# A change to a kernel

A Trainium2 kernel in Tile for eight cores. Each change is traced through the code before it is run; then its result is given, and at the end why.

## The inputs

From the reference program:

~~~python
D_MODEL = 1024
BATCH = 1
SEQ = 1024
DEPTH = 1
N_MEM = 256
DN_HEADS = 4
DN_HEAD_DIM = 128
DN_CONV = 4
DN_CHUNK = 64
SA_HEADS = 4
SA_HEAD_DIM = 64
SA_KV_RANK = 128
IDX_HEADS = 8
IDX_DIM = 64
IDX_TOPK_MAX = 256
QBLOCK = 128
MEM_HEADS = 4
MEM_HEAD_DIM = 64
DN_WIDTH = DN_HEADS * DN_HEAD_DIM
SA_WIDTH = SA_HEADS * SA_HEAD_DIM
MEM_WIDTH = MEM_HEADS * MEM_HEAD_DIM
MIX_WIDTH = DN_WIDTH + SA_WIDTH + MEM_WIDTH
IN_SPLITS = (
    DN_WIDTH, DN_WIDTH, DN_WIDTH, DN_WIDTH, DN_HEADS, DN_HEADS,
    SA_WIDTH, SA_KV_RANK, SA_WIDTH, IDX_HEADS * IDX_DIM, IDX_DIM, IDX_HEADS,
    MEM_WIDTH, MEM_WIDTH,
)
IN_WIDTH = sum(IN_SPLITS)
DEEPNORM_ALPHA = (2.0 * DEPTH) ** 0.25
DEEPNORM_BETA = (8.0 * DEPTH) ** -0.25
LN_EPS = 1e-5
RMS_EPS = 1e-6
kernel_name = 'hybrid_deltanet_dsa_memory_deepnorm'
_drawn_inputs = setup_float32
def setup_float32(seed: int = 0) -> dict:
    key = jax.random.key(0)
    ks = jax.random.split(key, 14)
    nrm = jax.random.normal
    x = nrm(ks[0], (BATCH, SEQ, D_MODEL), jnp.float32)
    mem = nrm(ks[1], (BATCH, N_MEM, D_MODEL), jnp.float32)
    w_in = nrm(ks[2], (DEPTH, D_MODEL, IN_WIDTH), jnp.float32) * D_MODEL ** -0.5
    v0 = 2 * DN_WIDTH
    w_in = w_in.at[:, :, v0:v0 + DN_WIDTH].multiply(DEEPNORM_BETA)
    conv_w = nrm(ks[3], (DEPTH, DN_CONV, 3 * DN_WIDTH), jnp.float32) * DN_CONV ** -0.5
    dn_a_log = jnp.log(jax.random.uniform(ks[4], (DEPTH, DN_HEADS), jnp.float32, 1.0, 16.0))
    dt = jnp.exp(jax.random.uniform(ks[5], (DEPTH, DN_HEADS), jnp.float32,
                                    float(np.log(1e-3)), float(np.log(1e-1))))
    dn_dt_bias = dt + jnp.log(-jnp.expm1(-dt))
    dn_norm_w = 1.0 + 0.02 * nrm(ks[6], (DEPTH, DN_HEAD_DIM), jnp.float32)
    kv_norm_w = 1.0 + 0.02 * nrm(ks[7], (DEPTH, SA_KV_RANK), jnp.float32)
    w_uk = nrm(ks[8], (DEPTH, SA_HEADS, SA_KV_RANK, SA_HEAD_DIM), jnp.float32) * SA_KV_RANK ** -0.5
    w_uv = nrm(ks[9], (DEPTH, SA_HEADS, SA_KV_RANK, SA_HEAD_DIM), jnp.float32) * (SA_KV_RANK ** -0.5 * DEEPNORM_BETA)
    w_mem_kv = nrm(ks[10], (DEPTH, D_MODEL, 2 * MEM_WIDTH), jnp.float32) * D_MODEL ** -0.5
    w_mem_kv = w_mem_kv.at[:, :, MEM_WIDTH:].multiply(DEEPNORM_BETA)
    w_out = nrm(ks[11], (DEPTH, MIX_WIDTH, D_MODEL), jnp.float32) * (MIX_WIDTH ** -0.5 * DEEPNORM_BETA)
    ln_g = 1.0 + 0.02 * nrm(ks[12], (DEPTH, D_MODEL), jnp.float32)
    ln_b = 0.02 * nrm(ks[13], (DEPTH, D_MODEL), jnp.float32)
    return {'x': x, 'mem': mem, 'w_in': w_in, 'conv_w': conv_w, 'dn_a_log': dn_a_log,
            'dn_dt_bias': dn_dt_bias, 'dn_norm_w': dn_norm_w, 'kv_norm_w': kv_norm_w,
            'w_uk': w_uk, 'w_uv': w_uv, 'w_mem_kv': w_mem_kv, 'w_out': w_out,
            'ln_g': ln_g, 'ln_b': ln_b}
def setup_float32(seed=0):
    import zlib
    import numpy as np
    out = dict(_drawn_inputs(seed))
    spreads = {}
    factors = {'mem': 6.608,
     'dn_a_log': 2.915,
     'dn_norm_w': 59.472,
     'kv_norm_w': 26.665,
     'w_uk': 2.796,
     'w_mem_kv': 5.886,
     'ln_g': 8.359,
     'ln_b': 7.939}
    for name, (base, spread) in spreads.items():
        noise = np.random.default_rng([zlib.crc32(name.encode()), seed]).standard_normal(out[name].shape)
        drawn = base * np.exp(spread * noise) if base else spread * noise
        out[name] = __import__('jax').numpy.asarray(drawn.astype(out[name].dtype))
    for name, factor in factors.items():
        out[name] = (out[name] * factor).astype(out[name].dtype)
    return out
def setup_inputs():
    return {k: jnp.asarray(v).astype(jnp.bfloat16) for k, v in setup_float32(0).items()}
~~~

## The kernel

This version passes the check below. Parts that the changes do not touch are left out, as marked.

~~~python
import math
import ml_dtypes
import numpy as np
import concourse.bass as bass
from concourse import mybir
from concourse.libnrt import PhysicalAddress, get_dma_mask_from_physical, logical_to_physical_core_id
F32 = mybir.dt.float32
BF = mybir.dt.bfloat16
FP16 = mybir.dt.float16
A = mybir.AluOpType
AF = mybir.ActivationFunctionType
AX = mybir.AxisListType
GROUPS = [list(range(8))]
ALPHA = 2.0 ** 0.25
NIT = 11
BIS_MID = 3.0
SHIFT = 2.0 ** -10
COARSE = range(1, 9)
def input_shard_spec():
    return {}
def _consts():
    i = np.arange(128)
    ident = np.eye(128, dtype=np.float32)
# ... lines 24 to 61 left out
def kernel(tc, ins, outs):
    nc = tc.nc
    V, S, G, T = nc.vector, nc.scalar, nc.gpsimd, nc.tensor
# ... lines 65 to 76 left out
    def mm(tile, out_ap, lhsT, rhs, start=True, stop=True):
        ins_ = T.matmul(out_ap, lhsT=lhsT, rhs=rhs, start=start, stop=stop)
        _chain(tile, ins_)
        return ins_
    def tr(tile, out_ap, in_ap, ident):
        ins_ = T.transpose(out_ap, in_ap, ident)
        _chain(tile, ins_)
        return ins_
    NOSYNC = mybir.DependencyInfo(mybir.DependencyClass.NoSync, mybir.DependencyReason.DATA)
    SYNC = mybir.DependencyInfo(mybir.DependencyClass.Sync, mybir.DependencyReason.DATA)
    def after(a, b, kind=NOSYNC):
        tc.add_manual_dep(a.ins, b.ins.name, kind, reason="order")
    phase = {"pre": None, "members": []}
    def new_phase(name):
        pre = S.preload_act_table_set(name)
        for m in phase["members"]:
            after(pre, m)
        phase["pre"], phase["members"] = pre, []
    def act(out_ap, in_ap, func, **kw):
        ins_ = S.activation(out_ap, in_ap, func, **kw)
        if func in (AF.Ln, AF.Tanh):
            after(ins_, phase["pre"])
            phase["members"].append(ins_)
        return ins_
    def _chain(tile, ins_):
        prev = last.get(id(tile))
        if prev is not None:
            tc.add_manual_dep(
                ins_.ins, prev[1].ins.name,
                mybir.DependencyInfo(mybir.DependencyClass.NoSync, mybir.DependencyReason.DATA),
                reason="order in bank",
            )
        last[id(tile)] = (tile, ins_)
    with tc.sbuf_pool(name="sb", bufs=1) as sb, tc.psum_pool(name="pp", bufs=1) as pp:
        def st(shape, dt, name):
            return sb.tile(shape, dt, name=name)
        def ps(dt=F32, cols=None):
            cols = cols or (512 if dt == F32 else 1024)
            return pp.tile([128, cols], dt, name="ps", tag="ps", bufs=3)
        def qs(dt=F32):
            return pp.tile([128, 512 if dt == F32 else 1024], dt, name="qs", tag="qs", bufs=1)
        def big():
            return pp.tile([128, 1024], F32, name="big", tag="big", bufs=1)
# ... lines 120 to 125 left out
        xh = sb.tile([128, 4, 1024], BF, name="xh", tag="B8a", bufs=1)
        xhalo = st([3, 1024], BF, "xhalo")
        win = w_in[0].rearrange("(kt p) n -> p kt n", p=128)
        wkw = st([128, 8, 72], BF, "wkw")
# ... lines 130 to 133 left out
        wqi = sb.tile([128, 8, 512], BF, name="wqi", tag="B8b", bufs=1)
        nc.sync.dma_start(wqi[:], win[:, :, 2696:3208])
        mem = sb.tile([128, 2, 1024], BF, name="mem", tag="B4m", bufs=1)
# ... lines 137 to 152 left out
        ident = cb[:, 0:128]
# ... lines 154 to 159 left out
        ident16 = st([128, 128], FP16, "ident16")
# ... lines 161 to 165 left out
        G.memset(wukT[:], 0.0)
        pay1 = st([128, 256], FP16, "pay1")
        all1 = st([128, 8, 256], FP16, "all1")
        with tc.manual_schedule(engines={mybir.EngineType.PE, mybir.EngineType.DVE, mybir.EngineType.Activation}):
            xoT = st([128, 8, 128], BF, "xoT")
            for e in range(2):
                p = ps(BF)
                for kt in range(4):
                    tr(p, p[:, kt * 128 : kt * 128 + 128], xo[:, (4 * e + kt) * 128 : (4 * e + kt) * 128 + 128], ident)
                (S.copy if e else V.tensor_copy)(xoT[:, 4 * e : 4 * e + 4, :], p[:, 0:512].rearrange("p (a b) -> p a b", a=4))
            payk = st([128, 128], FP16, "payk")
            allk = st([128, 8, 128], FP16, "allk")
            pk = ps()
            for e in range(2):
                for kt in range(8):
                    mm(pk, pk[64 * e : 64 * e + 64, 0:128], wkw[:, kt, 0:64], xoT[:, kt, :], kt == 0, kt == 7)
            i_payk = V.tensor_copy(payk[:], pk[:, 0:128])
            with tc.collective(replica_groups=GROUPS, shared_outs=[allk[:]], sems=1, stream="ag1") as cc:
                cc.remote_dma_broadcast_einops(allk[:], payk[:], remote_sem=cc.sems[0], repeat="R p f -> S p R f")
# ... lines 185 to 190 left out
            for kt in range(8):
                mm(p, p[:, 0:8], xoT[:, kt, :], wkw[:, kt, 64:72], kt == 0, kt == 7)
            S.copy(wcol[:], p[:, 0:8])
            dgs = st([128, 8, 128], FP16, "dgs")
            for j in range(8):
                V.tensor_scalar(dgs[:, j, :], ident16[:], wcol[:, j : j + 1], None, op0=A.mult)
            for u in range(2):
                p = ps()
# ... lines 199 to 204 left out
            memT = sb.tile([128, 8, 256], BF, name="memT", tag="B4c", bufs=1)
            def mem_t(t):
                p = ps(BF) if t else qs(BF)
                for kt in range(8):
                    tr(p, p[:, kt * 128 : kt * 128 + 128], mem[:, t, kt * 128 : kt * 128 + 128], ident)
                V.tensor_copy(memT[:, :, t * 128 : t * 128 + 128], p[:].rearrange("p (a b) -> p a b", a=8))
            late = []
            def ld(out_ap, in_ap):
                i_ = nc.sync.dma_start(out_ap, in_ap)
                late.append(i_)
                after(i_, i_tick, SYNC)
                if len(late) > 1:
                    after(i_, late[-2])
            ld(xh[:, 2:4, :], xhv[:, 2:4, :])
            ld(xhalo[:], x[0, bass.ds(half * 509, 3), :])
            wdn = sb.tile([128, 8, 4, 128], BF, name="wdn", tag="B8c", bufs=1)
            def load_wdn(b):
                ld(wdn[:, :, b, :], w_in[0][:, bass.ds(h * 128 + 512 * b, 128)].rearrange("(kt p) n -> p kt n", p=128))
# ... lines 223 to 227 left out
            cmk = sb.tile([128, 1024], BF, name="cmk", tag="B2c", bufs=1)
# ... lines 229 to 251 left out
            wom = sb.tile([128, 2, 1024], BF, name="wom", tag="B8a", bufs=1)
            ld(wom[:], ins["w_out"][0, 768:1024, :].rearrange("(kt p) n -> p kt n", p=128))
            xTh = [sb.tile([128, 4, 512], BF, name="xT%d" % e, tag="B4x%d" % e, bufs=1) for e in range(2)]
            def xt(kt, sl=slice(0, 512)):
                return xTh[kt // 4][:, kt % 4, sl]
            xhT = st([128, 8, 4], BF, "xhT")
            wb2 = st([128, 8, 2], BF, "wb2")
            def x_part(t):
                for e in range(2):
                    p = ps(BF)
                    for kt in range(4):
                        tr(p, p[:, kt * 128 : kt * 128 + 128], xh[:, t, (4 * e + kt) * 128 : (4 * e + kt) * 128 + 128], ident)
                    (S.copy if e else V.tensor_copy)(xTh[e][:, :, t * 128 : t * 128 + 128], p[:, 0:512].rearrange("p (a b) -> p a b", a=4))
            def x_halo():
                p = ps(BF)
                for kt in range(8):
                    tr(p, p[:, kt * 4 : kt * 4 + 3], xhalo[:, kt * 128 : kt * 128 + 128], ident[0:3, 0:3])
                V.tensor_copy(xhT[:, :, 0:3], p[:, 0:32].rearrange("p (a b) -> p a b", a=8)[:, :, 0:3])
# ... lines 270 to 272 left out
            def gate_mm():
                gp = gt["p"] = ps()
                for n in range(4):
                    for kt in range(8):
                        mm(gp, gp[:, 2 * n : 2 * n + 2], xt(kt, slice(n * 128, n * 128 + 128)), wb2[:, kt, :], kt == 0, kt == 7)
                graw = gt["raw"] = st([128, 4, 2], F32, "graw")
                S.copy(graw[:], gp[:, 0:8].rearrange("p (a b) -> p a b", a=4))
# ... lines 280 to 284 left out
            def gate_tanh():
                act(g4[:, 0, :], gt["raw"][:, :, 0:1].rearrange("p a o -> p (a o)"), AF.Tanh, scale=0.5)
                G.tensor_scalar(btok[:], g4[:, 0, :], 1.0, 0.5, op0=A.add, op1=A.mult)
            beta = st([128, 512], BF, "beta")
            def gate_beta():
                p = ps()
                for n in range(4):
                    mm(p, p[:, n * 128 : n * 128 + 128], btok[:, n : n + 1].to_broadcast([128, 128]), ident)
                S.copy(beta[:], p[:])
            ga = g4[:, 5, :]
            def hs_prep():
                V.tensor_copy(hs[:, 0:3], hsc[:, 0:3])
                act(nA[:], hs[:, 1:2], AF.Exp)
                V.tensor_scalar(nwh[:], hs[:, 2:3], 0.5, None, op0=A.mult)
            def gate_soft():
                araw = gt["raw"][:, :, 1:2].rearrange("p a o -> p (a o)")
                act(g4[:, 1, :], araw, AF.Abs, bias=hs[:, 0:1])
                act(g4[:, 2, :], g4[:, 1, :], AF.Exp, scale=-1.0)
                act(g4[:, 3, :], g4[:, 2, :], AF.Ln, bias=col(2))
                G.tensor_scalar(g4[:, 4, :], araw, hs[:, 0:1], 0.0, op0=A.add, op1=A.max)
                G.tensor_tensor(g4[:, 4, :], g4[:, 4, :], g4[:, 3, :], op=A.add)
                G.tensor_scalar(ga, g4[:, 4, :], nA[:], -1.0, op0=A.mult, op1=A.mult)
            gcol = st([128, 4], F32, "gcol")
            E = st([128, 512], BF, "E")
# ... lines 309 to 312 left out
            def gate_cum():
                pcum = ps()
                mm(pcum, pcum[:, 0:4], triu, ga)
                S.copy(gcol[:], pcum[:, 0:4])
                grep = gt["rep"] = ps()
                for n in range(4):
                    mm(grep, grep[:, n * 128 : n * 128 + 128], g4[:, 5, n : n + 1].to_broadcast([128, 128]), triu)
            def gate_dec():
                grep = gt["rep"]
                dif = sb.tile([128, 512], F32, name="dif", tag="T2", bufs=6)
# ... lines 323 to 338 left out
            kqp = {}
            def kq_proj(b, part=None):
                if part in (None, 0):
                    kqp[b] = ps()
                p = kqp[b]
                for kt in range(8) if part is None else range(4 * part, 4 * part + 4):
                    mm(p, p[:], wdn[:, kt, b, :], xt(kt), kt == 0, kt == 7)
                if part in (None, 1):
                    S.copy(hp[:, b, 3:515], p[:])
            def kq_halo(bs, ring=ps):
                p = ring()
                for b in bs:
                    for kt in range(8):
                        mm(p, p[:, 4 * b : 4 * b + 3], wdn[:, kt, b, :], xhT[:, kt, 0:3], kt == 0, kt == 7)
                n0, n1 = bs[0], bs[-1] + 1
                src = p[:, 4 * n0 : 4 * n1].rearrange("p (a b) -> p a b", b=4)[:, :, 0:3]
                if n0 == 2:
                    S.activation(hp[:, n0:n1, 0:3], src, AF.Copy, scale=halfc)
                else:
                    V.tensor_scalar(hp[:, n0:n1, 0:3], src, halfc, None, op0=A.mult)
            cvp, cth = {}, {}
            def kq_conv_mm(b):
                py = cvp[b] = ps()
                for j in range(4):
                    mm(py, py[:], cd[:, b * 4 + j, :], hp[:, b, j : j + 512], j == 0, j == 3)
            def kq_conv_th(b):
                th = cth[b] = sb.tile([128, 512], F32, name="th", tag="T2", bufs=6)
                act(th[:], cvp[b][:], AF.Tanh, scale=0.5)
            def kq_x2(b):
                x2[b] = st([128, 512], BF, "x2%d" % b)
                V.scalar_tensor_tensor(x2[b][:], cth[b][:], 1.0, cvp[b][:], op0=A.add, op1=A.mult)
            sc = big()
            rls = {}
            def S_(i):
                j, c = i // 2, i % 2
                p = pa.tile([128, 512], F32, name="lg", tag="lg%d" % (i % 3), bufs=1) if i % 3 else qs()
                T.matmul(p[:].rearrange("p (a b) -> p a b", a=4), lhsT=qiT[j % 2][:, j // 2, :], rhs=allk[:, 4 * c : 4 * c + 4, :], start=True, stop=True)
                rl = rls[i] = sb.tile([128, 512], FP16, name="rl", tag="rl", bufs=4)
                if c == 0:
                    S.activation(rl[:], p[:], AF.Relu)
                else:
                    V.tensor_scalar(rl[:], p[:], 0.0, None, op0=A.max)
            def A_(i):
                j, c = i // 2, i % 2
                T.matmul(sc[:, 512 * c : 512 * c + 512], lhsT=dgs[:, j, :], rhs=rls[i][:], start=j == 0, stop=j == 7)
            xn = {}
            pn = {}
            def rstd(key, sq, mul, add):
                p = ps()
                for n in range(4):
                    mm(p, p[:, n : n + 1], sq[:, n * 128 : n * 128 + 128], ones[:, 0:1])
                r4 = st([128, 4], F32, "r4%s" % key)
                rb4 = pn[key] = st([128, 4], BF, "rb4%s" % key)
                if key == "o":
                    act(r4[:], p[:, 0:4], AF.Identity, scale=mul, bias=col(3))
                else:
                    V.tensor_scalar(r4[:], p[:, 0:4], mul, add, op0=A.mult, op1=A.add)
                G.tensor_tensor(rb4[:], r4[:], col(6).to_broadcast([128, 4]), op=A.pow)
            def rep_row(rb4):
                p = ps()
                for n in range(4):
                    mm(p, p[:, n * 128 : n * 128 + 128], rb4[:, n : n + 1].to_broadcast([128, 128]), ident)
                return p
            def norm_a(b):
                sq = sb.tile([128, 512], BF, name="sq", tag="sq", bufs=2)
                V.tensor_tensor(sq[:], x2[b][:], x2[b][:], op=A.mult)
                if b == 1:
                    rstd(b, sq, 1.0, 4e-6)
                else:
                    rstd(b, sq, 128.0, 128 * 4e-6)
            def norm_b(b):
                p = rep_row(pn[b])
                xn[b] = st([128, 512], BF, "xn%d" % b)
                if b == 0:
                    rp = sb.tile([128, 512], BF, name="sq", tag="sq", bufs=2)
                    S.copy(rp[:], p[:])
                    G.tensor_tensor(xn[b][:], x2[b][:], rp[:], op=A.mult)
                    return
                V.tensor_tensor(xn[b][:], x2[b][:], p[:], op=A.mult)
# ... lines 418 to 420 left out
            def ck_a():
                pc_ = ckp[0] = qs()
                for kt in range(8):
                    mm(pc_, pc_[:, 0:128], xoT[:, kt, :], wc[:, kt, :], kt == 0, kt == 7)
                S.activation(cj[:], pc_[:, 0:128], AF.Square, scale=128.0 ** -0.5, accum_out=css[:, 0:1])
                G.tensor_scalar(css[:, 1:2], css[:, 0:1], 1e-6, None, op0=A.add)
                G.tensor_tensor(css[:, 2:3], css[:, 1:2], col(6), op=A.pow)
            def ck_b():
                pc_ = ckp[0]
                V.scalar_tensor_tensor(pay1[:, 128:256], pc_[:, 0:128], css[:, 2:3], kvw[:], op0=A.mult, op1=A.mult)
                pct = qs(FP16)
                tr(pct, pct[:, 0:128], pay1[:, 128:256], ident16[:])
                S.copy(pay1[:, 0:128], pct[:, 0:128])
                with tc.collective(replica_groups=GROUPS, shared_outs=[all1[:]], sems=1, stream="ag1c") as cc:
                    cc.remote_dma_broadcast_einops(all1[:], pay1[:], remote_sem=cc.sems[0], repeat="R p f -> S p R f")
                    cc.wait_inc(cc.sems[0], 16, acquire=[all1[:]])
# ... lines 437 to 485 left out
            LT = st([128, 512], BF, "LT")
# ... lines 487 to 490 left out
            X = st([128, 512], BF, "X0")
            XT = st([128, 512], BF, "XT0")
# ... lines 493 to 500 left out
            def mask_l(lv):
                Lss[lv] = sb.tile([128, 512], BF, name="Ls", tag="Ls", bufs=6)
                (V if lv < 3 else G).tensor_tensor(v4(Lss[lv]), v4(LT), b4(lmask[lv]), op=A.mult)
# ... lines 504 to 516 left out
            def inv_a(lv, g):
                p = ps()
                for n in range(2):
                    mm(p, p[:, c2[n]], Lss[lv][:, csl[2 * g + n]], Xg[g][:, c2[n]])
                P1 = P1s[g] = sb.tile([128, 256], BF, name="P1", tag="P1%d" % g, bufs=2)
                S.activation(P1[:], p[:, 0:256], AF.Copy, scale=-1.0)
            def inv_b(lv, g):
                P1 = P1s[g]
                p = ps()
                for n in range(2):
                    mm(p, p[:, c2[n]], ident, XTg[g][:, c2[n]], True, False)
                    mm(p, p[:, c2[n]], P1[:, c2[n]], XTg[g][:, c2[n]], False, True)
                if lv < 6:
                    for n in range(2):
                        o = slice(256 + n * 128, 384 + n * 128)
                        mm(p, p[:, o], ident, Xg[g][:, c2[n]], True, False)
                        mm(p, p[:, o], XTg[g][:, c2[n]], P1[:, c2[n]], False, True)
                    XX = sb.tile([128, 512], BF, name="XX", tag="Xq%d" % g, bufs=2)
                    S.copy(XX[:], p[:])
                    Xg[g], XTg[g] = XX[:, 256:512], XX[:, 0:256]
                else:
                    S.copy(XTend[:, g * 256 : g * 256 + 256], p[:, 0:256])
# ... lines 539 to 566 left out
            def big1():
                return pb.tile([128, 1024], F32, name="big1", tag="big1", bufs=1)
# ... lines 569 to 573 left out
            scs = sb.tile([128, 1024], F32, name="scs", tag="B4a", bufs=1)
            V.scalar_tensor_tensor(scs[:], sc[:], rB, cmk[:], op0=A.mult, op1=A.add)
            sch = sb.tile([128, 1024], FP16, name="sch", tag="B2d", bufs=1)
# ... lines 577 to 581 left out
            cjk = sb.tile([128, 1024], BF, name="cjk", tag="cjk", bufs=1)
            def bisect(k):
                m_ = mid[:, k : k + 1]
                w_ = 2.0 ** -k
                V.tensor_scalar(cjk[:], (sch if k in COARSE else scs)[:], m_, 0.0, op0=A.is_ge, op1=A.add, accum_out=cnt[:, k : k + 1])
                V.tensor_scalar(uu[:, k : k + 1], cnt[:, k : k + 1], 255.5, w_, op0=A.is_ge, op1=A.mult)
                V.scalar_tensor_tensor(mid[:, k + 1 : k + 2], uu[:, k : k + 1], -w_ / 2 + SHIFT * ((k + 1 in COARSE) - (k in COARSE)), m_, op0=A.add, op1=A.add)
            ngm = sb.tile([128, 1024], BF, name="ngm", tag="B2b", bufs=1)
            def bisect_end():
# ... lines 591 to 597 left out
                cand = sb.tile([128, 1024], F32, name="cand", tag="B4e", bufs=1)
# ... lines 599 to 612 left out
            U = st([128, 512], BF, "U")
            NT = st([128, 512], BF, "NT")
            Qp = st([128, 512], BF, "Qp")
            def f_conv(js):
                for j in js:
                    mm(pv, pv[:, 512:1024], cd[:, 8 + j, :], hp[:, 2, j : j + 512], j == 0, j == 3)
            def f_vact():
                S.activation(vraw[:], pv[:, 512:1024], AF.Copy, scale=0.5)
                th = sb.tile([128, 512], F32, name="th", tag="T2", bufs=6)
                act(th[:], vraw[:], AF.Tanh)
                G.tensor_scalar(th[:], th[:], 1.0, None, op0=A.add)
                G.tensor_tensor(x2[2][:], th[:], vraw[:], op=A.mult)
                G.tensor_tensor(vbT[:], x2[2][:], beta[:], op=A.mult)
            def f_v(ks):
                for kt in ks:
                    mm(pv, pv[:, 0:512], wdn[:, kt, 2, :], xt(kt), kt == 0, kt == 7)
            def f_z(ks):
                for kt in ks:
                    mm(bz, bz[:, 0:512], wdn[:, kt, 3, :], xt(kt), kt == 0, kt == 7)
            def f_km():
                for kt in range(8):
                    mm(bz, bz[0:64, 512:768], wkv[:, kt, 0, :], memT[:, kt, :], kt == 0, kt == 7)
            def f_vm(t):
                for kt in range(8):
                    mm(bz, bz[:, 768 + 64 * t : 832 + 64 * t], memT[:, kt, t * 128 : t * 128 + 128], wkv[:, kt, 1, :], kt == 0, kt == 7)
            def f_qz(ks):
                for kt in ks:
                    mm(pr, pr[:, 0:512], wqz[:, kt, :, :].rearrange("p a b -> p (a b)"), xt(kt), kt == 0, kt == 7)
            def f_zs(ks):
                for kt in ks:
                    mm(pzs, pzs[:, 0:256], xoT[:, kt, :], wzs[:, kt, :], kt == 0, kt == 7)
            inv_a(3, 0)
            inv_a(3, 1)
            pv = big1()
            f_v([0, 1])
# ... lines 648 to 655 left out
            f_v([4, 5])
            pwt = qs(BF)
            for hp2 in range(2):
                tr(pwt, pwt[:, hp2 * 128 : hp2 * 128 + 128], wuk[:, 2 * hp2 : 2 * hp2 + 2, :].rearrange("p a b -> p (a b)"), ident)
            for hh in range(4):
                o = (hh % 2) * 64
# ... lines 662 to 664 left out
            f_v([6, 7])
            kq_halo([2], qs)
            S.copy(hp[:, 2, 3:515], pv[:, 0:512])
            ck_a()
# ... lines 669 to 672 left out
            norm_b(0)
            qnT = xn[0]
            gdg = st([128, 4, 128], BF, "gdg")
            gdl = st([128, 4, 128], BF, "gdl")
            gdf = sb.tile([128, 512], F32, name="gdf", tag="T2", bufs=6)
            G.tensor_tensor(v4(gdf), b4(ident), gl[:].unsqueeze(2).to_broadcast([128, 4, 128]), op=A.mult)
            bisect(3)
            inv_b(5, 0)
            inv_b(5, 1)
            f_conv([0, 1, 2, 3])
            S.activation(vraw[:], pv[:, 512:1024], AF.Copy, scale=0.5)
            bz = big()
            inv_a(6, 0)
            inv_a(6, 1)
            f_km()
            vth = st([128, 512], BF, "vth")
            act(vth[:], vraw[:], AF.Tanh)
            G.tensor_tensor(vbT[:], vraw[:], beta[:], op=A.mult)
            i_x22 = G.tensor_tensor(x2[2][:], vth[:], vbT[:], op=A.mult)
            G.tensor_copy(gdg[:], v4(gdf))
            G.tensor_tensor(gdl[:], v4(gdf), gdg[:], op=A.subtract)
            G.tensor_tensor(qgT[:], qnT[:], eg[:], op=A.mult)
            bisect(4)
            ck_b()
            inv_b(6, 0)
            inv_b(6, 1)
            zraw = st([128, 512], BF, "zraw")
            ptk = qs(BF)
            for n in range(4):
                tr(ptk, ptk[:, csl[n]], kbe[:, csl[n]], ident)
            for n in range(4):
                tr(ptk, ptk[:, 512 + n * 128 : 640 + n * 128], knT[:, csl[n]], ident)
            S.copy(Bk[:], ptk[:, 0:512])
            for n in range(4):
                S.activation(kd[:, csl[n]], ptk[:, 512 + n * 128 : 640 + n * 128], AF.Copy, scale=gdec[:, n : n + 1])
            XT = XTend
            bisect(5)
            bisect(6)
            f_vm(0)
            f_vm(1)
            p = ps()
            for n in range(4):
                mm(p, p[:, csl[n]], XT[:, csl[n]], Bk[:, csl[n]])
            S.activation(Wn[:], p[:], AF.Copy, scale=-1.0)
            f_z(range(4))
            pbv = ps()
            for n in range(4):
                mm(pbv, pbv[:, csl[n]], vbT[:, csl[n]], ident, True, False)
                mm(pbv, pbv[:, csl[n]], x2[2][:, csl[n]], ident, False, True)
            S.copy(Bv[:], pbv[:])
            pqs = qs()
            for blk in range(2):
                for kt in range(8):
                    mm(pqs, pqs[:, blk * 128 : blk * 128 + 128], wbq[:, kt, 8 + blk * 128 : 136 + blk * 128], xoT[:, kt, :], kt == 0, kt == 7)
            qsT = st([128, 256], FP16, "qsT")
            S.activation(qsT[:], pqs[:, 0:256], AF.Copy, scale=0.125)
            p = ps()
            for n in range(4):
# ... lines 731 to 734 left out
                mm(p, p[:, csl[n]], XT[:, csl[n]], Bv[:, csl[n]])
            S.copy(U[:], p[:])
            f_z(range(4, 8))
            kmT = st([64, 256], FP16, "kmT")
            vmt = st([128, 2, 2, 64], FP16, "vmt")
            AT = st([128, 512], BF, "AT")
            qab = st([128, 512], FP16, "qab")
            bisect(7)
            bisect(8)
            aw = [sb.tile([128, 2, 8, 256], BF, name="allo%d" % c, tag="B8b" if c == 0 else "B8c", bufs=1) for c in range(2)]
# ... lines 745 to 748 left out
            PQh = [sb.tile([128, 2, 1024], FP16, name="PQ", tag="B4x0", bufs=1)]
            PQ = [
                sb.tile([128, 1024], FP16, name="PQa", tag="B2d", bufs=1)[:],
                None,
                PQh[0][:, 0, :],
                PQh[0][:, 1, :],
# ... lines 755 to 757 left out
            def at_s(hh, halves=(0, 1)):
                if halves[0] == 0:
                    sp_[hh] = big1() if hh % 2 == 0 else big()
                p = sp_[hh]
                for c in halves:
                    cs = slice(512 * c, 512 * c + 512)
                    mm(p, p[:, cs].rearrange("p (a b) -> p a b", a=4), qab[:, hh * 128 : hh * 128 + 128], all1[:, 4 * c : 4 * c + 4, 0:128], True, False)
                for c in halves:
                    cs = slice(512 * c, 512 * c + 512)
                    rs = slice(64 * c, 64 * c + 64)
                    mm(p, p[:, cs], k2[rs, 1024 + hh * 128 : 1152 + hh * 128], k2[rs, cs], False, True)
            def at_max(hh):
                sm = sm_[hh] = sb.tile([128, 1024], F32, name="sm", tag="B4e" if hh % 2 else "B4a", bufs=1)
                V.tensor_tensor_reduce(sm[:], sp_[hh][:], ngm[:], -1.0, 3e38, A.add, A.min, ast[:, hh : hh + 1])
            def at_exp(hh):
                act(PQ[hh], sm_[hh][:], AF.Exp, scale=-1.0, bias=ast[:, hh : hh + 1], accum_out=ast[:, 4 + hh : 5 + hh])
            def at_t(hh, ring=None):
                if ring:
                    b_ = tb_[hh] = ring()
                    p = tp_[hh] = [b_[:, 0:512], b_[:, 512:1024]]
                else:
                    b_, p = None, [ps(), ps()]
                    tp_[hh] = [p[0][:], p[1][:]]
                for r in range(8):
                    mm(b_ or p[r // 4], p[r // 4][:, (r % 4) * 128 : (r % 4) * 128 + 128], PQ[hh][:, r * 128 : r * 128 + 128], ident16[:])
            def at_cp(hh, eng=None):
                p = tp_[hh]
                if hh < 2:
                    PT = sb.tile([128, 1024], FP16, name="PT", tag="PT", bufs=2)[:]
                else:
                    if hh == 2:
                        pt_t["t"] = sb.tile([128, 2, 1024], FP16, name="PTt", tag="B4x1", bufs=1)
                    PT = pt_t["t"][:, hh - 2, :]
                pt_t[hh] = PT
                if eng:
                    eng(PT, tb_[hh][:])
                    return
                S.copy(PT[:, 0:512], p[0])
                V.tensor_copy(PT[:, 512:1024], p[1])
            def at_l(hh):
                for r in range(8):
                    mm(plat, plat[:, hh * 128 : hh * 128 + 128], all1[:, r, 128:256], pt_t[hh][:, r * 128 : r * 128 + 128], r == 0, r == 7)
            def at_lc(hh):
                S.activation(lat[:, hh * 128 : hh * 128 + 128], plat[:, hh * 128 : hh * 128 + 128], AF.Copy, scale=1.0 / 64)
            pmq = st([128, 4, 256], FP16, "pmq")
            pmT = st([128, 2, 512], FP16, "pmT")
            pms = {}
            def ma_s(u):
                p = pms[u] = qs() if u else ps()
                for t in range(2):
                    mm(p, p[:, t * 256 : t * 256 + 256], qm[0:64, (2 * u + t) * 128 : (2 * u + t) * 128 + 128], kmT[:])
            def ma_m(u):
                V.tensor_reduce(mst[:, 2 * u : 2 * u + 2], pms[u][:].rearrange("p (a b) -> p a b", a=2), axis=AX.X, op=A.max, negate=True)
            def ma_e(u):
                for t in (2 * u, 2 * u + 1):
                    act(pmq[:, t, :], pms[u][:, (t % 2) * 256 : (t % 2) * 256 + 256], AF.Exp, bias=mst[:, t : t + 1], accum_out=mst[:, 4 + t : 5 + t])
            dgm = dgs[:, 0:4, :]
            def ma_n():
                V.reciprocal(mst[:, 8:12], mst[:, 4:8])
                for t in range(4):
                    V.tensor_scalar(dgm[:, t, :], ident16[:], mst[:, 8 + t : 9 + t], 4.0, op0=A.mult, op1=A.mult)
            def ma_t(u):
                p = ps()
                for t in range(4):
                    mm(p, p[:, t * 128 : t * 128 + 128], pmq[:, t, u * 128 : u * 128 + 128], dgm[:, t, :])
                (S.copy if u else V.tensor_copy)(pmT[:, u, :], p[:])
            states = [st([128, 256], BF, "sp0")]
            G.memset(states[0][:, 0:128], 0.0)
            G.tensor_copy(states[0][:, 128:256], ident)
            def scan(n):
                w_ = 256 if n < 3 else 128
                cur = states[-1]
                p = ps()
                mm(p, p[:, 0:w_], gdg[:, n, :], cur[:, 0:w_], True, False)
                mm(p, p[:, 0:w_], gdl[:, n, :], cur[:, 0:w_], False, False)
                mm(p, p[:, 0:w_], NT[:, csl[n]], cur[:, 0:w_], False, False)
                mm(p, p[:, 0:128], kd[:, csl[n]], U[:, csl[n]], False, True)
                nb = st([128, 256], BF, "sp%d" % (n + 1))
                S.copy(nb[:, 0:w_], p[:, 0:w_])
                states.append(nb)
            scan(0)
# ... lines 839 to 845 left out
            Ar = sb.tile([128, 512], BF, name="sq", tag="sq", bufs=2)
            scan(1)
            S.copy(Ar[:], pat[:])
            G.tensor_tensor(AT[:], Ar[:], E[:], op=A.mult)
            S.copy(zraw[:], bz[:, 0:512])
            bisect(9)
            scan(2)
            at_s(0)
            S.copy(kmT[:], bz[0:64, 512:768])
            S.copy(vmt[:], bz[:, 768:896].rearrange("p (a b) -> p a b", a=2).unsqueeze(2).to_broadcast([128, 2, 2, 64]))
            scan(3)
            all2 = st([128, 8, 128], BF, "all2")
# ... lines 858 to 862 left out
            PQ[1] = sb.tile([128, 1024], FP16, name="PQb", tag="cjk", bufs=1)[:]
            th = sb.tile([128, 512], F32, name="th", tag="T2", bufs=6)
            act(th[:], zraw[:], AF.Tanh, scale=0.5)
            sz = st([128, 512], BF, "sz")
            G.tensor_scalar(th[:], th[:], 1.0, nwh[:], op0=A.add, op1=A.mult)
            G.tensor_tensor(sz[:], th[:], zraw[:], op=A.mult)
            pr = qs()
            pq = ps()
            for n in range(4):
# ... lines 872 to 907 left out
            ot = sb.tile([128, 512], F32, name="ot", tag="T2", bufs=6)
            V.tensor_tensor(ot[:], po[:], sz[:], op=A.mult)
            S.activation(osq[:], po[:], AF.Square)
            ma_s(0)
            ma_s(1)
# ... lines 913 to 916 left out
            th = sb.tile([128, 512], F32, name="th", tag="T2d", bufs=2)
            act(th[64:128, :], r8[64:128, 0:512], AF.Tanh, scale=4.0)
            rstd("o", osq, 1.0 / 128, 1e-6)
            ma_e(0)
            ma_e(1)
            at_cp(0, V.tensor_copy)
            V.scalar_tensor_tensor(szm[64:128, :], th[64:128, :], 1.0, r8[64:128, 0:512], op0=A.add, op1=A.mult)
            nc.sync.dma_start(szm[0:64, :], szm[64:128, :])
            at_t(1, big)
            at_cp(1, S.copy)
            por = rep_row(pn["o"])
            pay2 = st([128, 8, 64], BF, "pay2")
            all3 = st([128, 8, 64], BF, "all3")
            V.tensor_tensor(pay2[:].rearrange("p a b -> p (a b)"), ot[:], por[:], op=A.mult)
            with tc.collective(replica_groups=GROUPS, shared_outs=[all3[:]], sems=1, stream="a2a") as cc:
                cc.remote_dma_broadcast_einops(all3[:], pay2[:], remote_sem=cc.sems[0], rearrange="R p S f -> S p R f")
                cc.wait_inc(cc.sems[0], 16, acquire=[all3[:]])
            ma_n()
            at_t(2, big1)
            at_cp(2, S.copy)
            ma_t(0)
            ma_t(1)
            at_t(3, big)
            plat = qs()
            at_l(0)
            at_cp(3, S.copy)
            pzs = ps()
            f_zs(range(8))
            szs = st([128, 256], BF, "szs")
            th2 = sb.tile([128, 512], F32, name="th", tag="T2d", bufs=2)
            S.activation(r8[:, 512:768], pzs[:, 0:256], AF.Copy, scale=0.125)
            act(th2[:, 0:256], r8[:, 512:768], AF.Tanh, scale=4.0)
            G.tensor_scalar(th2[:, 0:256], th2[:, 0:256], 1.0, None, op0=A.add)
            G.tensor_tensor(szs[:], th2[:, 0:256], r8[:, 512:768], op=A.mult)
            pom = ps()
            for u in range(2):
# ... lines 953 to 958 left out
            ztn = sb.tile([128, 256], F32, name="ztn", tag="T2d", bufs=2)
            V.tensor_tensor(ztn[:].rearrange("p (a b) -> p a b", a=4), szs[:].rearrange("p (a b) -> p a b", a=4), ast[:, 8:12].unsqueeze(2).to_broadcast([128, 4, 64]), op=A.mult)
            at_l(1)
            at_l(2)
            at_l(3)
            S.activation(lat[:], plat[:], AF.Copy, scale=1.0 / 64)
            new_phase("natural_log_exp_and_others")
            py = [big1(), big()]
            def f_py3(c):
                for hh in range(4):
                    mm(py[c], py[c][:, 0:512], all3[:, 2 * hh : 2 * hh + 2, :].rearrange("p a b -> p (a b)"), wo[:, hh, 512 * c : 512 * c + 512], hh == 0, False)
            pz = [ps(), ps()]
            def f_py4():
                for c in range(2):
                    for u in range(2):
                        for e in range(2):
                            rs = slice(64 * e, 64 * e + 64)
                            hh = 2 * u + e
                            mm((pz if e else py)[c], py[c][:, 0:512] if e == 0 else pz[c][:], all4[rs, 2 * hh : 2 * hh + 2, :].rearrange("p a b -> p (a b)"), wom[rs, u, 512 * c : 512 * c + 512], e == 1 and u == 0, e == 1 and u == 1)
# ... lines 978 to 986 left out
            for e in range(2):
                tr(p, p[:, e * 128 : e * 128 + 128], osq_[:, e * 128 : e * 128 + 128], ident)
            V.tensor_copy(osT[:], p[:, 0:256])
            f_py4()
            z = sb.tile([128, 1024], F32, name="z", tag="B4a", bufs=1)
            for c in range(2):
                cs = slice(512 * c, 512 * c + 512)
                V.scalar_tensor_tensor(z[:, cs], xo[:, cs], ALPHA, pz[c][:], op0=A.mult, op1=A.add)
            for c in range(2):
                cs = slice(512 * c, 512 * c + 512)
                for hp2 in range(2):
                    mm(py[c], py[c][:, 0:512], osT[:, hp2 * 128 : hp2 * 128 + 128], wo[:, 4 + hp2, cs], False, hp2 == 1)
            lngb = sb.tile([128, 2, 1024], BF, name="lngb", tag="B4c", bufs=1)
            lng, lnb = lngb[:, 0, :], lngb[:, 1, :]
            ld(lng, ins["ln_g"][0:1, :].to_broadcast([128, 1024]))
            ld(lnb, ins["ln_b"][0:1, :].to_broadcast([128, 1024]))
        lnc = st([128, 16], F32, "lnc")
        lc = lambda i: lnc[:, i : i + 1]
        zj = sb.tile([128, 1024], BF, name="zj", tag="B2b", bufs=1)
        for c in range(2):
            cs = slice(512 * c, 512 * c + 512)
            V.scalar_tensor_tensor(z[:, cs], z[:, cs], 1.0, py[c][:, 0:512], op0=A.mult, op1=A.add, accum_out=lc(c))
            V.tensor_scalar(lc(2 + c), lc(c), -1.0 / 16384, None, op0=A.mult)
            S.activation(zj[:, cs], z[:, cs], AF.Square, scale=1.0 / 32, bias=lc(2 + c), accum_out=lc(4 + c))
        pb_pool.__exit__(None, None, None)
        V.tensor_scalar(lc(6), lc(2), lc(3), 16.0, op0=A.add, op1=A.mult)
        G.tensor_tensor(lc(7), lc(2), lc(3), op=A.subtract)
        G.tensor_tensor(lc(8), lc(7), lc(7), op=A.mult)
        G.tensor_scalar(lc(9), lc(8), 256.0, 1e-5, op0=A.mult, op1=A.add)
        G.tensor_tensor(lc(10), lc(9), lc(4), op=A.add)
        act(lc(11), lc(5), AF.Ln, bias=lc(10))
        act(lc(12), lc(11), AF.Exp, scale=-0.5)
        z1 = sb.tile([128, 1024], F32, name="z1", tag="B4e", bufs=1)
        for c in range(2):
            cs = slice(512 * c, 512 * c + 512)
            V.scalar_tensor_tensor(z1[:, cs], z[:, cs], lc(6), lng[:, cs], op0=A.add, op1=A.mult)
        ov = out[0].rearrange("(a r f) c -> a f r c", a=2, r=8)
        zo = sb.tile([128, 1024], BF, name="zo", tag="B2c", bufs=1)
        for c in range(4):
            cs = slice(256 * c, 256 * c + 256)
            V.scalar_tensor_tensor(zo[:, cs], z1[:, cs], lc(12), lnb[:, cs], op0=A.mult, op1=A.add)
        with tc.collective(replica_groups=GROUPS, shared_outs=[aw[0][:], aw[1][:]], sems=4, stream="out") as cc:
            for arm in tc.SwitchCoreId([mybir.EngineType.Pool]):
                me = arm.logical % 8
# ... lines 1031 to 1037 left out
                for c in range(4):
                    if me:
                        cc.remote_dma(allo[c][:, me, :], zo[:, 256 * c : 256 * c + 256], remote_sem=cc.sems[c], pid=dst.pnc, routing_id=dst.rid, dma_engine_mask=masks[me])
                    else:
                        cc.wait_inc(cc.sems[c], total, acquire=[allo[c]])
        nc.sync.dma_start(ov[0][:, 0, :], zo[0:64, :])
        nc.scalar.dma_start(ov[1][:, 0, :], zo[64:128, :])
        for c in range(4):
# ... lines 1046 to 1049 left out
~~~

## The check

Each version is built for the chip and then run in the instruction-level simulator with its race detector on. The run must end, and the outputs must be finite and agree with the reference within bounds. A version can fail by a data race, a semaphore race, a deadlock, NaN or inf, wrong values, a read of memory that it has not written, or a refusal by the build. The simulator fills memory that was never written with NaN and refuses most reads of bytes that still belong to an earlier tile. Tile gives a tile its slot at its first write; tiles of one tag take their slots in the order in which the code first writes them, while other ready work may be reordered; a deadlock over slots is found when the kernel is built.

## Change 1, to the kernel above

~~~diff
--- before.py
+++ after.py
@@ -176,9 +176,8 @@
             payk = st([128, 128], FP16, "payk")
             allk = st([128, 8, 128], FP16, "allk")
             pk = ps()
-            for e in range(2):
-                for kt in range(8):
-                    mm(pk, pk[64 * e : 64 * e + 64, 0:128], wkw[:, kt, 0:64], xoT[:, kt, :], kt == 0, kt == 7)
+            for kt in range(8):
+                mm(pk, pk[:, 0:128], wkw[:, kt, 0:64].unsqueeze(1).to_broadcast([128, 2, 64]), xoT[:, kt, :], kt == 0, kt == 7)
             i_payk = V.tensor_copy(payk[:], pk[:, 0:128])
             with tc.collective(replica_groups=GROUPS, shared_outs=[allk[:]], sems=1, stream="ag1") as cc:
                 cc.remote_dma_broadcast_einops(allk[:], payk[:], remote_sem=cc.sems[0], repeat="R p f -> S p R f")
@@ -631,16 +630,16 @@
                     mm(bz, bz[:, 0:512], wdn[:, kt, 3, :], xt(kt), kt == 0, kt == 7)
             def f_km():
                 for kt in range(8):
-                    mm(bz, bz[0:64, 512:768], wkv[:, kt, 0, :], memT[:, kt, :], kt == 0, kt == 7)
+                    mm(bz, bz[:, 512:768], wkv[:, kt, :, :].rearrange("p a b -> p (a b)"), memT[:, kt, :], kt == 0, kt == 7)
             def f_vm(t):
-                for kt in range(8):
-                    mm(bz, bz[:, 768 + 64 * t : 832 + 64 * t], memT[:, kt, t * 128 : t * 128 + 128], wkv[:, kt, 1, :], kt == 0, kt == 7)
+                mm(bz, bz[:, 768 + 64 * t : 832 + 64 * t], kmT[64:128, t * 128 : t * 128 + 128], ident16[64:128, 64:128])
             def f_qz(ks):
                 for kt in ks:
                     mm(pr, pr[:, 0:512], wqz[:, kt, :, :].rearrange("p a b -> p (a b)"), xt(kt), kt == 0, kt == 7)
             def f_zs(ks):
                 for kt in ks:
                     mm(pzs, pzs[:, 0:256], xoT[:, kt, :], wzs[:, kt, :], kt == 0, kt == 7)
+            kmT = st([128, 256], FP16, "kmT")
             inv_a(3, 0)
             inv_a(3, 1)
             pv = big1()
@@ -673,9 +672,7 @@
             norm_b(0)
             qnT = xn[0]
             gdg = st([128, 4, 128], BF, "gdg")
-            gdl = st([128, 4, 128], BF, "gdl")
-            gdf = sb.tile([128, 512], F32, name="gdf", tag="T2", bufs=6)
-            G.tensor_tensor(v4(gdf), b4(ident), gl[:].unsqueeze(2).to_broadcast([128, 4, 128]), op=A.mult)
+            G.tensor_tensor(gdg[:], b4(ident), gl[:].unsqueeze(2).to_broadcast([128, 4, 128]), op=A.mult)
             bisect(3)
             inv_b(5, 0)
             inv_b(5, 1)
@@ -689,8 +686,6 @@
             act(vth[:], vraw[:], AF.Tanh)
             G.tensor_tensor(vbT[:], vraw[:], beta[:], op=A.mult)
             i_x22 = G.tensor_tensor(x2[2][:], vth[:], vbT[:], op=A.mult)
-            G.tensor_copy(gdg[:], v4(gdf))
-            G.tensor_tensor(gdl[:], v4(gdf), gdg[:], op=A.subtract)
             G.tensor_tensor(qgT[:], qnT[:], eg[:], op=A.mult)
             bisect(4)
             ck_b()
@@ -708,13 +703,14 @@
             XT = XTend
             bisect(5)
             bisect(6)
-            f_vm(0)
-            f_vm(1)
+            S.copy(kmT[:], bz[:, 512:768])
             p = ps()
             for n in range(4):
                 mm(p, p[:, csl[n]], XT[:, csl[n]], Bk[:, csl[n]])
             S.activation(Wn[:], p[:], AF.Copy, scale=-1.0)
             f_z(range(4))
+            f_vm(0)
+            f_vm(1)
             pbv = ps()
             for n in range(4):
                 mm(pbv, pbv[:, csl[n]], vbT[:, csl[n]], ident, True, False)
@@ -735,7 +731,6 @@
                 mm(p, p[:, csl[n]], XT[:, csl[n]], Bv[:, csl[n]])
             S.copy(U[:], p[:])
             f_z(range(4, 8))
-            kmT = st([64, 256], FP16, "kmT")
             vmt = st([128, 2, 2, 64], FP16, "vmt")
             AT = st([128, 512], BF, "AT")
             qab = st([128, 512], FP16, "qab")
@@ -805,7 +800,7 @@
             def ma_s(u):
                 p = pms[u] = qs() if u else ps()
                 for t in range(2):
-                    mm(p, p[:, t * 256 : t * 256 + 256], qm[0:64, (2 * u + t) * 128 : (2 * u + t) * 128 + 128], kmT[:])
+                    mm(p, p[:, t * 256 : t * 256 + 256], qm[0:64, (2 * u + t) * 128 : (2 * u + t) * 128 + 128], kmT[0:64, :])
             def ma_m(u):
                 V.tensor_reduce(mst[:, 2 * u : 2 * u + 2], pms[u][:].rearrange("p (a b) -> p a b", a=2), axis=AX.X, op=A.max, negate=True)
             def ma_e(u):
@@ -829,7 +824,6 @@
                 cur = states[-1]
                 p = ps()
                 mm(p, p[:, 0:w_], gdg[:, n, :], cur[:, 0:w_], True, False)
-                mm(p, p[:, 0:w_], gdl[:, n, :], cur[:, 0:w_], False, False)
                 mm(p, p[:, 0:w_], NT[:, csl[n]], cur[:, 0:w_], False, False)
                 mm(p, p[:, 0:128], kd[:, csl[n]], U[:, csl[n]], False, True)
                 nb = st([128, 256], BF, "sp%d" % (n + 1))
@@ -851,7 +845,6 @@
             bisect(9)
             scan(2)
             at_s(0)
-            S.copy(kmT[:], bz[0:64, 512:768])
             S.copy(vmt[:], bz[:, 768:896].rearrange("p (a b) -> p a b", a=2).unsqueeze(2).to_broadcast([128, 2, 2, 64]))
             scan(3)
             all2 = st([128, 8, 128], BF, "all2")
@@ -923,7 +916,11 @@
             V.scalar_tensor_tensor(szm[64:128, :], th[64:128, :], 1.0, r8[64:128, 0:512], op0=A.add, op1=A.mult)
             nc.sync.dma_start(szm[0:64, :], szm[64:128, :])
             at_t(1, big)
+            pzs = ps()
+            f_zs(range(8))
+            S.activation(r8[:, 512:768], pzs[:, 0:256], AF.Copy, scale=0.125)
             at_cp(1, S.copy)
+            ma_n()
             por = rep_row(pn["o"])
             pay2 = st([128, 8, 64], BF, "pay2")
             all3 = st([128, 8, 64], BF, "all3")
@@ -931,20 +928,16 @@
             with tc.collective(replica_groups=GROUPS, shared_outs=[all3[:]], sems=1, stream="a2a") as cc:
                 cc.remote_dma_broadcast_einops(all3[:], pay2[:], remote_sem=cc.sems[0], rearrange="R p S f -> S p R f")
                 cc.wait_inc(cc.sems[0], 16, acquire=[all3[:]])
-            ma_n()
             at_t(2, big1)
             at_cp(2, S.copy)
+            plat = qs()
+            at_l(0)
             ma_t(0)
             ma_t(1)
             at_t(3, big)
-            plat = qs()
-            at_l(0)
             at_cp(3, S.copy)
-            pzs = ps()
-            f_zs(range(8))
             szs = st([128, 256], BF, "szs")
             th2 = sb.tile([128, 512], F32, name="th", tag="T2d", bufs=2)
-            S.activation(r8[:, 512:768], pzs[:, 0:256], AF.Copy, scale=0.125)
             act(th2[:, 0:256], r8[:, 512:768], AF.Tanh, scale=4.0)
             G.tensor_scalar(th2[:, 0:256], th2[:, 0:256], 1.0, None, op0=A.add)
             G.tensor_tensor(szs[:], th2[:, 0:256], r8[:, 512:768], op=A.mult)
@@ -1000,31 +993,31 @@
             lng, lnb = lngb[:, 0, :], lngb[:, 1, :]
             ld(lng, ins["ln_g"][0:1, :].to_broadcast([128, 1024]))
             ld(lnb, ins["ln_b"][0:1, :].to_broadcast([128, 1024]))
-        lnc = st([128, 16], F32, "lnc")
-        lc = lambda i: lnc[:, i : i + 1]
-        zj = sb.tile([128, 1024], BF, name="zj", tag="B2b", bufs=1)
-        for c in range(2):
-            cs = slice(512 * c, 512 * c + 512)
-            V.scalar_tensor_tensor(z[:, cs], z[:, cs], 1.0, py[c][:, 0:512], op0=A.mult, op1=A.add, accum_out=lc(c))
-            V.tensor_scalar(lc(2 + c), lc(c), -1.0 / 16384, None, op0=A.mult)
-            S.activation(zj[:, cs], z[:, cs], AF.Square, scale=1.0 / 32, bias=lc(2 + c), accum_out=lc(4 + c))
-        pb_pool.__exit__(None, None, None)
-        V.tensor_scalar(lc(6), lc(2), lc(3), 16.0, op0=A.add, op1=A.mult)
-        G.tensor_tensor(lc(7), lc(2), lc(3), op=A.subtract)
-        G.tensor_tensor(lc(8), lc(7), lc(7), op=A.mult)
-        G.tensor_scalar(lc(9), lc(8), 256.0, 1e-5, op0=A.mult, op1=A.add)
-        G.tensor_tensor(lc(10), lc(9), lc(4), op=A.add)
-        act(lc(11), lc(5), AF.Ln, bias=lc(10))
-        act(lc(12), lc(11), AF.Exp, scale=-0.5)
-        z1 = sb.tile([128, 1024], F32, name="z1", tag="B4e", bufs=1)
-        for c in range(2):
-            cs = slice(512 * c, 512 * c + 512)
-            V.scalar_tensor_tensor(z1[:, cs], z[:, cs], lc(6), lng[:, cs], op0=A.add, op1=A.mult)
-        ov = out[0].rearrange("(a r f) c -> a f r c", a=2, r=8)
-        zo = sb.tile([128, 1024], BF, name="zo", tag="B2c", bufs=1)
-        for c in range(4):
-            cs = slice(256 * c, 256 * c + 256)
-            V.scalar_tensor_tensor(zo[:, cs], z1[:, cs], lc(12), lnb[:, cs], op0=A.mult, op1=A.add)
+            lnc = st([128, 16], F32, "lnc")
+            lc = lambda i: lnc[:, i : i + 1]
+            zj = sb.tile([128, 1024], BF, name="zj", tag="B2b", bufs=1)
+            for c in range(2):
+                cs = slice(512 * c, 512 * c + 512)
+                V.scalar_tensor_tensor(z[:, cs], z[:, cs], 1.0, py[c][:, 0:512], op0=A.mult, op1=A.add, accum_out=lc(c))
+                V.tensor_scalar(lc(2 + c), lc(c), -1.0 / 16384, None, op0=A.mult)
+                S.activation(zj[:, cs], z[:, cs], AF.Square, scale=1.0 / 32, bias=lc(2 + c), accum_out=lc(4 + c))
+            pb_pool.__exit__(None, None, None)
+            V.tensor_scalar(lc(6), lc(2), lc(3), 16.0, op0=A.add, op1=A.mult)
+            G.tensor_tensor(lc(7), lc(2), lc(3), op=A.subtract)
+            G.tensor_tensor(lc(8), lc(7), lc(7), op=A.mult)
+            G.tensor_scalar(lc(9), lc(8), 256.0, 1e-5, op0=A.mult, op1=A.add)
+            G.tensor_tensor(lc(10), lc(9), lc(4), op=A.add)
+            act(lc(11), lc(5), AF.Ln, bias=lc(10))
+            act(lc(12), lc(11), AF.Exp, scale=-0.5)
+            z1 = sb.tile([128, 1024], F32, name="z1", tag="B4e", bufs=1)
+            for c in range(2):
+                cs = slice(512 * c, 512 * c + 512)
+                V.scalar_tensor_tensor(z1[:, cs], z[:, cs], lc(6), lng[:, cs], op0=A.add, op1=A.mult)
+            ov = out[0].rearrange("(a r f) c -> a f r c", a=2, r=8)
+            zo = sb.tile([128, 1024], BF, name="zo", tag="B2c", bufs=1)
+            for c in range(4):
+                cs = slice(256 * c, 256 * c + 256)
+                V.scalar_tensor_tensor(zo[:, cs], z1[:, cs], lc(12), lnb[:, cs], op0=A.mult, op1=A.add)
         with tc.collective(replica_groups=GROUPS, shared_outs=[aw[0][:], aw[1][:]], sems=4, stream="out") as cc:
             for arm in tc.SwitchCoreId([mybir.EngineType.Pool]):
                 me = arm.logical % 8
~~~

### Trace

1. Hunks in order.
 - (a) `pk`: sixteen half-width matmuls become eight, with `lhsT` `wkw[:, kt, 0:64].unsqueeze(1).to_broadcast([128, 2, 64])`.
 - (b) `f_km` fills all 128 partitions of `bz[:, 512:768]`; `f_vm` becomes one matmul per `t` from `kmT[64:128, ...]` and `ident16[64:128, 64:128]`; `kmT` becomes [128, 256] FP16, named earlier.
 - (c) `gdf` (tag T2) and `gdl` go; Pool writes `gdg` directly.
 - (d) The copy of `kmT` moves after `bisect(6)`; `f_vm(0/1)` move after `f_z(range(4))`.
 - (e) The old `kmT` line goes; `ma_s` reads `kmT[0:64, :]`.
 - (f) `scan` loses its `gdl` matmul; the late copy to `kmT` goes.
 - (g) `pzs`, `f_zs`, the `r8[:, 512:768]` write and `ma_n` move ahead of `rep_row`; `plat` and `at_l(0)` move ahead of `ma_t`.
 - (h) The layernorm tail, including `pb_pool.__exit__`, enters `manual_schedule`.

2. Hunk (a), values. Stationary column m = 64a + b reads `wkw[k, kt, b]`. Trips kt = 0, 4 and 7 have start True/False/False and stop False/False/True. Column 0 and column 64 both take `wkw` column 0, so rows 0:64 and 64:128 of `pk[:, 0:128]` hold the same product as before. Formerly two groups opened in different quadrants; now one start covers all four. `i_payk` reads all of it, written by the group.

3. Is the operand legal? Partitions come from dim 0 with 128 rows; the later dims are steps 0 and 1 within the row. The Trainium skill (SBUF) says later dims are element steps along the partition, and nothing here leaves the row. The output is 128 partitions by 128 fp32 columns, 512 bytes, in one bank. A step of 0 in a stationary operand also occurs in `rb4[:, n : n + 1].to_broadcast([128, 128])`. The remaining novelty is a two-dimensional free pattern on `lhsT`; no printed line refuses it, but that is a residual risk of the builder.

4. Hunk (b), index algebra. The former calls took `wkv[:, kt, 0, :]` to 64 output rows and `wkv[:, kt, 1, :]` to 64 output columns, so flattening (a b) gives 128 columns, K first and V second. `bz[0:64, 512:768]` is K transposed, and `bz[64:128, 512:768]` is V transposed over 256 memory tokens. For t = 0, `f_vm` forms out[m, n] = sum over k of kmT[64+k, m] · I[k, n] = V[m, n]; t = 1 uses tokens 128:256 and lands in columns 832:896. These are exactly the columns that `vmt` reads.
 Both operands start at partition 64 and have K = 64. Both are FP16, and the identity product is exact. `vmt` is FP16 anyway, so the earlier rounding gives the same value up to fp32 summation order.

5. Who writes each byte before `f_vm`? `S.copy(kmT[:], bz[:, 512:768])` writes all 128 by 256, after the eight `f_km` matmuls with stop at kt = 7. Closure name `kmT` is bound before either call. The V half of `wkv` is now read at `f_km` instead of after `bisect(6)`; the code between those two places is printed in full and contains no load, so the load is traced earlier. The second use, `kmT[0:64, :]`, pairs with `qm[0:64, ...]`: 64 rows on each side, both starting at 0.

6. PSUM bits and collisions in `bz`. It spans two banks: columns 0:512 and 512:1024. `f_z(range(4))` leaves a group open in the first bank. Does `f_vm` with start True break it? The Trainium skill (PSUM) limits the clearing to the bank of the output, here the second, so the z sum survives to `f_z(range(4, 8))`. In the second bank the km data is complete and only bits are cleared.
 Can ACT's read of columns 512:768 meet PE's write of 768:896? `f_vm` reads `kmT`, so it waits on that copy. The concurrent `f_z` is in the other bank. Both `f_vm` calls use the same row tile; the last different-row write in that bank is `f_km`, whose result must have reached `kmT` first. No overlap is left.

7. Cycle check for (d). ACT order: `kd` activations, `kmT` copy, `Wn`. The copy needs only `f_km`, which PE issued before `inv_b(6, ...)`. PE then does the XT·Bk product, `f_z`, `f_vm`. No PE instruction that the copy needs sits behind one that needs the copy.

8. Hunk (c). `gdg[:]` is [128, 4, 128], matching `b4(ident)` and the broadcast `gl`. It is an elementwise Pool operation in SBUF with no accumulation. It is written before `scan(0)`, once. The T2 ring of six has one tile fewer, so later tiles wait on tiles no later than before. `gdl` has no reader left: the `scan` hunk removes the only printed one.

9. Does dropping the low part alter values too much? `gl` seems to be the decay over a block of 128 tokens (its definition is left out). `dn_a_log` is a log of 1..16 times 2.915, so the rate is at least 1 and mostly hundreds; softplus of a unit normal averages near 0.8. Even rate 1 gives about exp(-100) across 128 tokens. The discarded half is a rounding of something practically zero. Were it not, the error would be about 2^-9 relative, as large as the rounding that `nb` in BF already applies. In `scan`, start stays on `gdg` and stop on `kd`, so the group is still well formed for n = 0, 1, 3.

10. Hunk (g), ring ps with three slots. Neighbouring tiles in code order are `pms[0]`, the rstd tile, `pzs`, `por`, the two `ma_t` tiles, `pom`. `pzs` needs an older tile gone. The printed reads of `po` (`ot` on DVE, `osq` on ACT) precede it, whichever ring holds it. `por` can take the rstd slot, read by the `act` of key "o", which precedes `ma_e(0)` on ACT. `ma_t(0)` takes the slot of `pms[0]`, read by `ma_e(0)`. `ma_t(1)` takes `pzs`, read by the moved activation, ahead of `at_cp(1)`. `pom` takes `por`, read by `pay2` on DVE, which comes before the `ma_t(0)` copy. Every wait points backwards.

11. Other moved reads. `xoT` is old. `wzs`: the code from the new place of `f_zs` to the old one is printed and has no load, so its load was already traced. `r8[:, 512:768]` is read later by the tanh and `szs`; `r8[64:128, 0:512]` occupies other columns. `ma_n` needs `mst[:, 4:8]` from `ma_e(0)` and `ma_e(1)`, ahead of it on ACT, and `dgs`, whose `A_` matmuls are long past. `plat` takes the single qs slot after `pms[1]`, read by `ma_e(1)`. `at_l(0)` reads `pt_t[0]`, written by `at_cp(0, V.tensor_copy)`. `at_t(3, big)` waits for `at_cp(1)`, which waits only for `pzs` and `at_t(1)` on PE.

12. Hunk (h). The instructions are unchanged; DVE and ACT now issue them in code order. DVE: z for c = 0, lc(2), z for c = 1, lc(3), lc(6), z1 twice, zo four times. ACT: Square twice, Ln, Exp. Square 0 needs lc(2); Ln needs Pool's lc(10), which needs lc(2), lc(3) and lc(4); zo needs Exp. None waits for something behind itself. `lng` loads come from the sync queue into B4c, which needs `memT` released; `memT`'s last printed reader is now `f_km`, earlier than before. `zj`, `z1` and `zo` take B2b, B4e and B2c after `ngm`, the odd `sm` and `cmk`, whose readers precede. The exit of `pb_pool` follows the last reads of `py`. Data waits do not depend on the scheduling mode.

13. Weighing. No fault follows on any schedule. The riskiest new access is `f_vm` from partitions 64:128 into the live `bz` bank, closed by the full `S.copy(kmT[:], bz[:, 512:768])` and by z living in the other bank. Smaller risks are the builder's view of the two-dimensional broadcast `lhsT` and the unseen lines. The forecast is that the version passes.

Verdict before the run: it passes the check (chance of passing: 84 in 100).

### Result

The version was refused by the build.

~~~text
AssertionError: matmul: the stationary operand (lhsT) lowers to [[576, 128], [0, 2], [1, 64]], which must be a [K, M] pattern with exactly one free dimension (got 3 dims including the partition dim); slice or rearrange lhsT so its free dims merge (the compiler back end: "RHS AP can only have one free dimension")
~~~

## Trying a fix

Step 3 named the pattern but left it as a residual risk. In the message, 576 is a row of `wkw` (8 · 72), [0, 2] the repeat from `to_broadcast([128, 2, 64])`, and [1, 64] the key columns. Steps 0 and 1 cannot merge, so the stationary operand of the new `pk` matmul has two free dimensions where one is allowed. The repair has to supply 128 columns per `kt` in exactly one free dimension to keep the eight full-width matmuls. Two DVE copies lay `wkw[:, :, 0:64]` twice in `wkk`. The tag "cjk" fits: its 2048 bytes equal 8 · 128 BF elements, and its printed users come after the `pk` matmuls. The flattened `wkv[:, kt, :, :]` in `f_km` likely merges, because its a and b are whole adjacent dimensions; `wqz` is flattened the same way in `f_qz`.

~~~diff
--- before.py
+++ after.py
@@ -176,7 +176,10 @@
             payk = st([128, 128], FP16, "payk")
             allk = st([128, 8, 128], FP16, "allk")
+            wkk = sb.tile([128, 8, 128], BF, name="wkk", tag="cjk", bufs=1)
+            for e in range(2):
+                V.tensor_copy(wkk[:, :, 64 * e : 64 * e + 64], wkw[:, :, 0:64])
             pk = ps()
             for kt in range(8):
-                mm(pk, pk[:, 0:128], wkw[:, kt, 0:64].unsqueeze(1).to_broadcast([128, 2, 64]), xoT[:, kt, :], kt == 0, kt == 7)
+                mm(pk, pk[:, 0:128], wkk[:, kt, :], xoT[:, kt, :], kt == 0, kt == 7)
             i_payk = V.tensor_copy(payk[:], pk[:, 0:128])
             with tc.collective(replica_groups=GROUPS, shared_outs=[allk[:]], sems=1, stream="ag1") as cc:
~~~

`wkk[:, kt, :]` lowers to 128 partitions and one run of 128 columns, which the builder accepts. Both halves hold the same weights, so the values of `pk` stay. The copies wait only for the load of `wkw`, and `cjk` later waits for the eight matmuls, so no cycle arises and no space is added. What may still show is a fault behind this refusal, in `f_vm`, the moved tiles or the scheduled tail; the trace found none there. Chance of passing: 79 in 100.

The patched version passed the check.

The run confirms that one merged run of columns is accepted and that values and races pass; it was not run on a chip. The patch cures the fault and keeps the eight full-width matmuls, at the price of two DVE copies. The forecast's "wait only for the load of `wkw`" is false: under `manual_schedule` they also follow DVE's `xoT` copy. The printed "cjk" tiles already need 2048 bytes, so `wkk` adds no space. That the slot is free at this point rests on the left-out lines holding no earlier "cjk" tile that is still read after the copies.

## Why change 1 failed

The deciding rule comes from the build's message: the stationary operand must be a [K, M] pattern with exactly one free dimension. Two free dimensions like these, of counts 2 and 64, merge only if the outer step equals inner step times inner count, here 1 · 64 = 64. Before the change, `wkw[:, kt, 0:64]` was a single run. Every `kt` builds the same shape, so kt = 0 already fails. The build refused the version, so no program exists for a chip.

The trace in hindsight. Step 3 named the right operand, and its "no printed line refuses it" is true, but it did not check whether the free dimensions merge. Step 13 went wrong in writing "No fault follows on any schedule" and in counting this operand among the smaller risks.

Step 3's precedent, `rb4[:, n : n + 1].to_broadcast([128, 128])`, has one free dimension of step 0. It shows that a zero step is allowed, not that two free dimensions are. Printed code gave a hint, though no proof: `f_qz` flattens its `lhsT` with `rearrange("p a b -> p (a b)")`, as does the new `f_km`, while the moving operand `allk[:, 4 * c : 4 * c + 4, :]` stays unflattened.

Step 9 also erred. It took softplus as averaging near 0.8 and ignored `dn_dt_bias`, which is the inverse softplus of values from 0.001 to 0.1, so it is negative throughout and mostly strongly so. At rate 1, exp(-100) is unfounded. Its fallback, a relative error near 2^-9, fits the run: the patched version drops `gdl` too and its values stay within the bounds.

To carry over. When a change broadcasts or reshapes a matmul's stationary operand, write out its [step, count] pairs and check that the free dimensions merge into one; a repeated block with outer step 0 over a run of 64 does not.
